# Final two output chunks merged into one norm tail, with start-up ordering, PE warm-up length and projection bank changes

A Trainium2 kernel in Tile, reviewed for correctness before it was run.

## The reference

~~~python
import jax
import jax.numpy as jnp
from jax import lax
import numpy as np
D_MODEL = 1024
BATCH = 1
SEQ = 512
DEPTH = 2
HEAD_DIM = 64
N_HEADS = D_MODEL // HEAD_DIM
SB_HEADS = N_HEADS // 2
NSA_HEADS = N_HEADS - SB_HEADS
NSA_KV_GROUPS = 2
FOX_HEADS = N_HEADS
CMP_LEN = 32
CMP_STRIDE = 16
SEL_LEN = 64
SEL_TOP = 16
WINDOW = 512
N_BRANCH = 3
Q_BLOCK = 128
ROPE_THETA = 500000.0
ROT_DIM = HEAD_DIM // 4
D_FF = 256 * ((8 * D_MODEL // 3 + 255) // 256)
CONV_WIDTH = 3
NORM_EPS = 1e-6
N_EVEN = (DEPTH + 1) // 2
N_ODD = DEPTH // 2
SB_W = SB_HEADS * HEAD_DIM
NSA_QW = NSA_HEADS * HEAD_DIM
NSA_KVW = NSA_KV_GROUPS * HEAD_DIM
EVEN_SPLITS = (SB_W, SB_W, SB_W, NSA_QW) + (NSA_KVW,) * 6 + (NSA_HEADS * N_BRANCH,)
EVEN_IN = sum(EVEN_SPLITS)
FOX_W = FOX_HEADS * HEAD_DIM
ODD_SPLITS = (FOX_W, FOX_W, FOX_W, FOX_HEADS)
ODD_IN = sum(ODD_SPLITS)
kernel_name = 'hybrid_stickbreak_nsa_fox_convffn'
def rmsnorm(x, g):
    x32 = x.astype(jnp.float32)
    y = x32 * lax.rsqrt(jnp.mean(x32 * x32, axis=-1, keepdims=True) + NORM_EPS)
    return y.astype(x.dtype) * g
def split_cols(h, sizes):
    offs = np.cumsum(sizes)[:-1].tolist()
    return jnp.split(h, offs, axis=-1)
def partial_rope(x, pos):
    half = ROT_DIM // 2
    inv_freq = ROPE_THETA ** (-(jnp.arange(half, dtype=jnp.float32) * 2.0 / ROT_DIM))
    ang = pos[:, None] * inv_freq[None, :]
    cos = jnp.cos(ang)[None, :, None, :].astype(x.dtype)
    sin = jnp.sin(ang)[None, :, None, :].astype(x.dtype)
    x1 = x[..., :half]
    x2 = x[..., half:ROT_DIM]
    return jnp.concatenate([x1 * cos - x2 * sin, x1 * sin + x2 * cos, x[..., ROT_DIM:]], axis=-1)
def masked_softmax(s, mask):
    s = jnp.where(mask, s, -jnp.inf)
    m = jnp.max(s, axis=-1, keepdims=True)
    m = jnp.where(jnp.isfinite(m), m, 0.0)
    e = jnp.where(mask, jnp.exp(s - m), 0.0)
    d = jnp.sum(e, axis=-1, keepdims=True)
    return e / jnp.where(d > 0, d, 1.0)
def sweep_query_blocks(fn, seq):
    out = lax.map(fn, jnp.arange(seq // Q_BLOCK))
    nb, bsz, q, nh, dh = out.shape
    return jnp.moveaxis(out, 0, 1).reshape(bsz, nb * q, nh, dh)
def stick_breaking_attention(q, k, v):
    bsz, seq, nh, dh = q.shape
    scale = dh ** -0.5
    kpos = jnp.arange(seq)
    def block(i):
        q0 = i * Q_BLOCK
        qb = lax.dynamic_slice_in_dim(q, q0, Q_BLOCK, axis=1)
        tpos = q0 + jnp.arange(Q_BLOCK)
        z = jnp.einsum('bqhd,bshd->bhqs', qb, k, preferred_element_type=jnp.float32) * scale
        mask = kpos[None, :] < tpos[:, None]
        log_keep = jnp.where(mask, jax.nn.log_sigmoid(-z), 0.0)
        after = lax.cumsum(log_keep, axis=3, reverse=True) - log_keep
        a = jnp.where(mask, jnp.exp(jax.nn.log_sigmoid(z) + after), 0.0)
        return jnp.einsum('bhqs,bshd->bqhd', a.astype(v.dtype), v)
    return sweep_query_blocks(block, seq)
def forgetting_attention(q, k, v, log_f):
    bsz, seq, nh, dh = q.shape
    scale = dh ** -0.5
    kpos = jnp.arange(seq)
    cum = jnp.transpose(jnp.cumsum(log_f, axis=1), (0, 2, 1))
    def block(i):
        q0 = i * Q_BLOCK
        qb = lax.dynamic_slice_in_dim(q, q0, Q_BLOCK, axis=1)
        cq = lax.dynamic_slice_in_dim(cum, q0, Q_BLOCK, axis=2)
        tpos = q0 + jnp.arange(Q_BLOCK)
        s = jnp.einsum('bqhd,bshd->bhqs', qb, k, preferred_element_type=jnp.float32) * scale
        s = s + (cq[..., :, None] - cum[..., None, :])
        p = masked_softmax(s, kpos[None, :] <= tpos[:, None])
        return jnp.einsum('bhqs,bshd->bqhd', p.astype(v.dtype), v)
    return sweep_query_blocks(block, seq)
def nsa_attention(q, k_cmp, v_cmp, k_slc, v_slc, k_win, v_win, gates, pos_k, pos_v, w_ck, w_cv):
    bsz, seq, nh, dh = q.shape
    ng = k_cmp.shape[2]
    rep = nh // ng
    scale = dh ** -0.5
    n_cmp = (seq - CMP_LEN) // CMP_STRIDE + 1
    c_start = jnp.arange(n_cmp) * CMP_STRIDE
    cidx = c_start[:, None] + jnp.arange(CMP_LEN)[None, :]
    def compress(t, pe, w):
        blocks = t[:, cidx] + pe[None, None, :, None, :]
        blocks = jnp.moveaxis(blocks, 3, 2).reshape(bsz, n_cmp, ng, CMP_LEN * dh)
        return blocks @ w
    cmp_end = c_start + CMP_LEN - 1
    kc = partial_rope(compress(k_cmp, pos_k, w_ck), cmp_end.astype(jnp.float32))
    vc = compress(v_cmp, pos_v, w_cv)
    n_sel = seq // SEL_LEN
    top = min(SEL_TOP, n_sel)
    ks = k_slc.reshape(bsz, n_sel, SEL_LEN, ng, dh).transpose(0, 3, 1, 2, 4)
    vs = v_slc.reshape(bsz, n_sel, SEL_LEN, ng, dh).transpose(0, 3, 1, 2, 4)
    sel_start = jnp.arange(n_sel) * SEL_LEN
    overlap = (c_start[:, None] < sel_start[None, :] + SEL_LEN) & (c_start[:, None] + CMP_LEN > sel_start[None, :])
    cmp_to_sel = overlap.astype(jnp.float32)
    blk = jnp.arange(n_sel)
    bi = jnp.arange(bsz)[:, None, None, None]
    gi = jnp.arange(ng)[None, :, None, None]
    kw = jnp.pad(k_win, ((0, 0), (WINDOW, 0), (0, 0), (0, 0)))
    vw = jnp.pad(v_win, ((0, 0), (WINDOW, 0), (0, 0), (0, 0)))
    def block(i):
        q0 = i * Q_BLOCK
        tpos = q0 + jnp.arange(Q_BLOCK)
        qb = lax.dynamic_slice_in_dim(q, q0, Q_BLOCK, axis=1).reshape(bsz, Q_BLOCK, ng, rep, dh)
        sc = jnp.einsum('bqgrd,bcgd->bgrqc', qb, kc, preferred_element_type=jnp.float32) * scale
        pc = masked_softmax(sc, cmp_end[None, :] <= tpos[:, None])
        o_cmp = jnp.einsum('bgrqc,bcgd->bqgrd', pc.astype(vc.dtype), vc)
        imp = jnp.einsum('bgrqc,cn->bgqn', pc, cmp_to_sel)
        cur = tpos // SEL_LEN
        causal = blk[None, :] <= cur[:, None]
        forced = (blk[None, :] == 0) | (blk[None, :] == cur[:, None]) | (blk[None, :] == cur[:, None] - 1)
        score = jnp.where(causal, jnp.where(forced, jnp.inf, imp), -jnp.inf)
        top_val, top_idx = lax.top_k(score, top)
        sel_ok = top_val > -jnp.inf
        kg = ks[bi, gi, top_idx]
        vg = vs[bi, gi, top_idx]
        kpos = top_idx[..., None] * SEL_LEN + jnp.arange(SEL_LEN)
        smask = sel_ok[..., None] & (kpos <= tpos[None, None, :, None, None])
        ss = jnp.einsum('bqgrd,bgqnld->bgrqnl', qb, kg, preferred_element_type=jnp.float32) * scale
        ps = masked_softmax(ss.reshape(bsz, ng, rep, Q_BLOCK, top * SEL_LEN),
                            smask.reshape(bsz, ng, 1, Q_BLOCK, top * SEL_LEN))
        ps = ps.reshape(bsz, ng, rep, Q_BLOCK, top, SEL_LEN)
        o_slc = jnp.einsum('bgrqnl,bgqnld->bqgrd', ps.astype(vg.dtype), vg)
        kwb = lax.dynamic_slice_in_dim(kw, q0, Q_BLOCK + WINDOW, axis=1)
        vwb = lax.dynamic_slice_in_dim(vw, q0, Q_BLOCK + WINDOW, axis=1)
        wpos = q0 - WINDOW + jnp.arange(Q_BLOCK + WINDOW)
        wmask = (wpos[None, :] >= 0) & (wpos[None, :] <= tpos[:, None]) & (wpos[None, :] > tpos[:, None] - WINDOW)
        sw = jnp.einsum('bqgrd,bkgd->bgrqk', qb, kwb, preferred_element_type=jnp.float32) * scale
        pw = masked_softmax(sw, wmask)
        o_win = jnp.einsum('bgrqk,bkgd->bqgrd', pw.astype(vwb.dtype), vwb)
        gb = lax.dynamic_slice_in_dim(gates, q0, Q_BLOCK, axis=1).reshape(bsz, Q_BLOCK, ng, rep, N_BRANCH)
        o = gb[..., 0:1] * o_cmp + gb[..., 1:2] * o_slc + gb[..., 2:3] * o_win
        return o.reshape(bsz, Q_BLOCK, nh, dh)
    return sweep_query_blocks(block, seq)
def even_mixer(h, w_in, pos_k, pos_v, w_ck, w_cv, w_out):
    bsz, seq, _ = h.shape
    sq, sk, sv, nq, kc, vc, ksl, vsl, kwn, vwn, g = split_cols(h @ w_in, EVEN_SPLITS)
    pos = jnp.arange(seq, dtype=jnp.float32)
    def heads(t):
        return t.reshape(bsz, seq, -1, HEAD_DIM)
    o_sb = stick_breaking_attention(heads(sq), heads(sk), heads(sv))
    o_nsa = nsa_attention(partial_rope(heads(nq), pos), heads(kc), heads(vc),
                          partial_rope(heads(ksl), pos), heads(vsl),
                          partial_rope(heads(kwn), pos), heads(vwn),
                          jax.nn.sigmoid(g.reshape(bsz, seq, NSA_HEADS, N_BRANCH)),
                          pos_k, pos_v, w_ck, w_cv)
    o = jnp.concatenate([o_sb.reshape(bsz, seq, SB_W), o_nsa.reshape(bsz, seq, NSA_QW)], axis=-1)
    return o @ w_out
def odd_mixer(h, w_in, b_f, w_out):
    bsz, seq, _ = h.shape
    q, k, v, f = split_cols(h @ w_in, ODD_SPLITS)
    log_f = jax.nn.log_sigmoid((f + b_f).astype(jnp.float32))
    o = forgetting_attention(q.reshape(bsz, seq, FOX_HEADS, HEAD_DIM),
                             k.reshape(bsz, seq, FOX_HEADS, HEAD_DIM),
                             v.reshape(bsz, seq, FOX_HEADS, HEAD_DIM), log_f)
    return o.reshape(bsz, seq, FOX_W) @ w_out
def conv_glu_ffn(h, w_in, conv_w, conv_b, w_out):
    a, b = jnp.split(h @ w_in, 2, axis=-1)
    taps = conv_w[:, None, :]
    a = lax.conv_general_dilated(a, taps, window_strides=(1,), padding=[(CONV_WIDTH - 1, 0)],
                                 dimension_numbers=('NWC', 'WIO', 'NWC'),
                                 feature_group_count=a.shape[-1]) + conv_b
    return (jax.nn.silu(a) * b) @ w_out
def setup_inputs(seed: int = 0) -> dict:
    key = jax.random.key(seed)
    k = jax.random.split(key, 17)
    def nrm(kk, shape, scale):
        return jax.random.normal(kk, shape, jnp.float32) * scale
    d = D_MODEL
    lc = CMP_LEN * HEAD_DIM
    return {
        'x': nrm(k[0], (BATCH, SEQ, d), 1.0),
        'attn_norm': 1.0 + nrm(k[1], (DEPTH, d), 0.02),
        'ffn_norm': 1.0 + nrm(k[2], (DEPTH, d), 0.02),
        'ev_w_in': nrm(k[3], (N_EVEN, d, EVEN_IN), d ** -0.5),
        'ev_cmp_pos_k': nrm(k[4], (N_EVEN, CMP_LEN, HEAD_DIM), 0.2),
        'ev_cmp_pos_v': nrm(k[5], (N_EVEN, CMP_LEN, HEAD_DIM), 0.2),
        'ev_cmp_w_k': nrm(k[6], (N_EVEN, lc, HEAD_DIM), lc ** -0.5),
        'ev_cmp_w_v': nrm(k[7], (N_EVEN, lc, HEAD_DIM), lc ** -0.5),
        'ev_w_out': nrm(k[8], (N_EVEN, SB_W + NSA_QW, d), (SB_W + NSA_QW) ** -0.5),
        'od_w_in': nrm(k[9], (N_ODD, d, ODD_IN), d ** -0.5),
        'od_b_f': 2.0 + nrm(k[10], (N_ODD, FOX_HEADS), 0.5),
        'od_w_out': nrm(k[11], (N_ODD, FOX_W, d), FOX_W ** -0.5),
        'ffn_w_in': nrm(k[12], (DEPTH, d, 2 * D_FF), d ** -0.5),
        'ffn_conv_w': nrm(k[13], (DEPTH, CONV_WIDTH, D_FF), CONV_WIDTH ** -0.5),
        'ffn_conv_b': nrm(k[14], (DEPTH, D_FF), 0.02),
        'ffn_w_out': nrm(k[15], (DEPTH, D_FF, d), D_FF ** -0.5),
        'final_norm': 1.0 + nrm(k[16], (d,), 0.02),
    }
def reference(x, attn_norm, ffn_norm, ev_w_in, ev_cmp_pos_k, ev_cmp_pos_v, ev_cmp_w_k, ev_cmp_w_v,
              ev_w_out, od_w_in, od_b_f, od_w_out, ffn_w_in, ffn_conv_w, ffn_conv_b, ffn_w_out,
              final_norm):
    for layer in range(DEPTH):
        h = rmsnorm(x, attn_norm[layer])
        if layer % 2 == 0:
            e = layer // 2
            x = x + even_mixer(h, ev_w_in[e], ev_cmp_pos_k[e], ev_cmp_pos_v[e],
                               ev_cmp_w_k[e], ev_cmp_w_v[e], ev_w_out[e])
        else:
            o = layer // 2
            x = x + odd_mixer(h, od_w_in[o], od_b_f[o], od_w_out[o])
        x = x + conv_glu_ffn(rmsnorm(x, ffn_norm[layer]), ffn_w_in[layer], ffn_conv_w[layer],
                             ffn_conv_b[layer], ffn_w_out[layer])
    return rmsnorm(x, final_norm)
_drawn_inputs = setup_inputs
def setup_inputs(seed=0):
    import zlib
    import numpy as np
    out = dict(_drawn_inputs(seed))
    spreads = {}
    factors = {'attn_norm': 3.165,
     'ffn_norm': 2.782,
     'ev_cmp_pos_k': 8.0,
     'ffn_conv_b': 4.187,
     'final_norm': 2.864}
    for name, (base, spread) in spreads.items():
        noise = np.random.default_rng([zlib.crc32(name.encode()), seed]).standard_normal(out[name].shape)
        drawn = base * np.exp(spread * noise) if base else spread * noise
        out[name] = jnp.asarray(drawn.astype(out[name].dtype))
    for name, factor in factors.items():
        out[name] = (out[name] * factor).astype(out[name].dtype)
    return out
~~~

## The kernel before

This version passed the check below.

Parts that the change does not touch are left out, as marked.

~~~python
from contextlib import ExitStack
import numpy as np
import concourse.bass as bass
import concourse.tile as tile
from concourse import mybir
from concourse._compat import with_exitstack
F32 = mybir.dt.float32
F32R = mybir.dt.float32r
BF = mybir.dt.bfloat16
AF = mybir.ActivationFunctionType
ALU = mybir.AluOpType
AX = mybir.AxisListType
PSUM = bass.MemoryType.PSUM
P = 128
SEQ = 512
D = 1024
NK = D // P
NF = 22
NB = SEQ // P
NEG = -1.0e30
EPS = 1e-6
POFF = ({0: 0, 1: 512, 3: 896, 2: 1024}, {2: 1280, 0: 1536, 1: 2048, 3: 2432})
TGRP = (((0, 0),), ((0, 1), (0, 3)), ((0, 2), (1, 2)), ((1, 0),), ((1, 1), (1, 3)))
EOFF = [0, 128, 384, 768]
NPERM = [0, 4, 1, 5, 2, 6, 3, 7]
class Fill:
    def __init__(self):
        self.q = []
    def add(self, *gens):
        self.q.extend([g, False] for g in gens)
    def _start(self, n):
        for it in self.q[:n]:
            if not it[1]:
# ... lines 34 to 51 left out
def pipeline(pairs, fill, steps):
    p1 = p2 = None
    for n, h in enumerate(list(pairs) + [None, None]):
# ... lines 55 to 67 left out
        if p1 is not None:
            seq.append(lambda: p1.T(2))
        if h is not None:
            seq.append(lambda: h.N(0))
        if p1 is not None:
            seq += [lambda: p1.T(3), lambda: p1.T(4)]
        f = steps(n)
        done = 0
        for m, a in enumerate(seq):
            a()
            want = f * (m + 1) // len(seq)
            fill.step(want - done)
            done = want
        p2, p1 = p1, h
@with_exitstack
def trunk(ctx, tc, A):
    nc = tc.nc
    pe, act, dve, pool, sp = nc.tensor, nc.scalar, nc.vector, nc.gpsimd, nc.sync
    EP = ctx.enter_context
    cp = EP(tc.tile_pool(name="cp", bufs=1))
    xp = EP(tc.tile_pool(name="xp", bufs=1))
    wp = EP(tc.tile_pool(name="wp", bufs=2))
    pp = EP(tc.tile_pool(name="pp", bufs=2, space=PSUM))
    def mm(out, l, r, st, sp_):
        pe.matmul(out, l, r, start=st, stop=sp_)
    def s_banks():
        return pp.tile([P, 2, SEQ], F32, tag="s", bufs=2, name="s")
    def s_bank():
        return s_banks()[:, 0]
    def table(last=None):
        if last is None:
            return act.preload_act_table_set("natural_log_exp_and_others").ins
        with tc.issue_after(last):
            return act.preload_act_table_set("natural_log_exp_and_others").ins
    silu = []
    X, XX = [], []
    def load_x(first=False):
        X.clear()
        XX.clear()
        for c in range(0, NK, 2):
            t = xp.tile([P, 2, SEQ], F32, tag=f"x{c // 2}", name=f"x{c // 2}")
            XX.append(t)
            for h in range(2):
                (act if first and c + h in (0, 2) else sp).dma_start(t[:, h], A["x"][c + h])
                X.append(t[:, h])
    def spare(n, shape, name, dt=F32):
        return xp.tile(shape, dt, tag=f"x{n}", name=name)
    XH = [xp.tile([P, SEQ], F32R, name=f"xh{c}") for c in range(NK)]
    XL = [xp.tile([P, SEQ], F32R, name=f"xl{c}") for c in range(NK)]
    ng = cp.tile([P, 5, NK], F32, name="ng")
    rstd = cp.tile([P, SEQ], F32, name="rstd")
    rtok = cp.tile([P, NB], F32, name="rtok")
    ident = cp.tile([P, P], F32, name="ident")
    maskb = cp.tile([P, 2, 2, P], BF, name="maskb")
    mk = cp.tile([P, SEQ], F32, name="mk")
    ones = cp.tile([P, P], F32, name="ones")
    conv = cp.tile([P, 2, NF, 4], F32, name="conv")
    mask32 = wp.tile([P, 2, 2, P], F32, tag="sq", bufs=2, name="mask32")
    def load_consts():
        for t, n in ((ones, "ones"), (ident, "ident"), (mask32, "mask2"), (mk, "mk"), (conv, "conv")):
            sp.dma_start(t, A[n])
        pool.tensor_copy(maskb, mask32)
    def warm():
        z = cp.tile([P, SEQ], BF, name="zero")
        pool.memset(z, 0.0)
        ps = pp.tile([P, SEQ], F32, tag="t", bufs=1, name="t")
        for n in range(8):
            mm(ps, z[:, 0:P], z, n == 0, n == 7)
    def weights(src, shape, alloc=None, pieces=1):
        w = wp.tile(shape, F32, tag="wraw", bufs=2, name="wraw")
        if pieces > 1:
            h = wp.tile(shape, F32R, tag="whi", bufs=2, name="whi")
            l = wp.tile(shape, F32R, tag="wlo", bufs=2, name="wlo")
            n = shape[1] // pieces
            for c in range(0, shape[1], n):
                sp.dma_start(w[:, c:c + n], src[:, c:c + n])
            return h, l, w
        sp.dma_start(w, src)
        if alloc is not None:
            h, l = alloc(shape)
        else:
            h = wp.tile(shape, F32R, tag="whi", bufs=2, name="whi")
            l = wp.tile(shape, F32R, tag="wlo", bufs=2, name="wlo")
# ... lines 151 to 153 left out
    def unit(src, use, ps=None, hl=None):
        h, l = weights(src, [P, NK, P]) if hl is None else hl
        yield
        ps = pp.tile([P, SEQ], F32, tag="mm", bufs=2, name="mm") if ps is None else ps()
        for k in range(NK):
            mm(ps, h[:, k], XH[k], k == 0, False)
            mm(ps, l[:, k], XH[k], False, False)
            mm(ps, h[:, k], XL[k], False, k == NK - 1)
            if k == NK - 1:
                use(ps)
            yield
    def vgroup(srcs, n, use, allocs=(None, None)):
        ws = [weights(s, [P, NK // 2, n], a) for s, a in zip(srcs, allocs)]
        yield
        for tb in range(NB):
            t = slice(tb * P, tb * P + P)
            ps = pp.tile([P, SEQ], F32, tag="mm", bufs=2, name="mm")
            for k in range(NK):
                h, l = ws[k // 4]
                o = ps[:, 0:n]
                mm(o, XH[k][:, t], h[:, k % 4], k == 0, False)
                mm(o, XH[k][:, t], l[:, k % 4], False, False)
                mm(o, XL[k][:, t], h[:, k % 4], False, k == NK - 1)
                if k == NK - 1:
                    use(tb, ps)
                if k % 2 == 1:
                    yield
    ACC = [None]
    def squares(c, eng=pool):
        sq = wp.tile([P, SEQ], F32, tag="sq", bufs=2, name="sq")
        act.activation(sq, X[c], AF.Square)
        if c == 0:
            ACC[0] = cp.tile([P, SEQ], F32, tag="acc", name="acc")
            eng.tensor_copy(ACC[0], sq)
        else:
            eng.tensor_add(ACC[0], ACC[0], sq)
    def feed(c, layer):
        scale_x(c, layer)
        squares(c)
    def scale_x(c, layer):
        g = ng[:, layer, c:c + 1]
        act.activation(XH[c], X[c], AF.Copy, scale=g)
        dve.scalar_tensor_tensor(XL[c], X[c], g, XH[c].bitcast(F32), op0=ALU.mult, op1=ALU.subtract)
    eps = cp.tile([P, 1], F32, name="eps")
    pool.memset(eps, EPS)
    def inv_sqrt(r, ss, n):
        t = wp.tile([P, SEQ], F32, tag="sq", bufs=2, name="rs_t")
        u = wp.tile([P, SEQ], F32, tag="sq", bufs=2, name="rs_u")
        t, u = t[:, :n], u[:, :n]
        dve.tensor_scalar(t, ss, 1.0 / D, EPS, op0=ALU.mult, op1=ALU.add)
        act.activation(u, ss, AF.Ln, bias=eps, scale=1.0 / D)
        act.activation(r, u, AF.Exp, scale=-0.5)
        dve.tensor_mul(u, r, r)
        dve.scalar_tensor_tensor(u, t, -0.5, u, op0=ALU.mult, op1=ALU.mult)
        dve.scalar_tensor_tensor(r, u, 1.5, r, op0=ALU.add, op1=ALU.mult)
    def finish(srcs, oh, ol):
        n = len(oh)
        m = NK - 1
        ws = [weights(src, [P, kn, P]) for src, kn in srcs]
        hw = [(h[:, k], l[:, k]) for (h, l), (_, kn) in zip(ws, srcs) for k in range(kn)]
        parts = (slice(0, 320), slice(320, SEQ))
        st = s_banks()
        pss, sqs = [], []
        def products(b, ks):
            t = parts[b]
            w = t.stop - t.start
            if b == len(pss):
                pss.append(pp.tile([P, SEQ], F32, tag="mm", bufs=2, name="mm"))
            ps = pss[b][:, 0:w]
            for k in ks:
                h, l = hw[k]
                mm(ps, h, oh[k][:, t], k == 0, False)
                mm(ps, l, oh[k][:, t], False, False)
                mm(ps, h, ol[k][:, t], False, k == n - 1)
        def square(b):
            t = parts[b]
            w = t.stop - t.start
            dve.tensor_add(X[m][:, t], X[m][:, t], pss[b][:, 0:w])
            sq = wp.tile([P, SEQ], F32, tag="sq2", bufs=2, name="sq")
            act.activation(sq[:, 0:w], X[m][:, t], AF.Square)
            sqs.append(sq[:, 0:w])
        def out(b):
            t = parts[b]
            w = t.stop - t.start
            inv_sqrt(rstd[:, t], st[:, b, 0:w], w)
            for c in (0, 2, 1, 4, 3, 6, 5):
                (pool if c in (1, 3, 5) else dve).tensor_mul(X[c][:, t], X[c][:, t], rstd[:, t])
            dve.scalar_tensor_tensor(X[m][:, t], X[m][:, t], ng[:, 4, m:m + 1], rstd[:, t], op0=ALU.mult, op1=ALU.mult)
            for c in range(0, NK, 2):
                (act if c in (0, 4) else sp).dma_start(A["out"][c:c + 2, :, t].rearrange("c p s -> p c s"), XX[c // 2][:, :, t])
        products(0, range(n))
        square(0)
        products(1, range(4))
        for b in range(2):
            mm(st[:, b, 0:parts[b].stop - parts[b].start], ones, ACC[0][:, parts[b]], True, False)
        mm(st[:, 0, 0:320], ones, sqs[0], False, True)
        products(1, range(4, n))
        out(0)
        square(1)
        mm(st[:, 1, 0:192], ones, sqs[1], False, True)
        out(1)
    def norm_stats(tok):
        st = s_banks()
        ps, ps2 = st[:, 0], st[:, 1]
        mm(ps, ones, ACC[0], True, True)
        inv_sqrt(rstd, ps, SEQ)
        if tok:
            for tb in range(NB):
                mm(ps2[:, tb:tb + 1], ACC[0][:, tb * P:tb * P + P], ones[:, 0:1], True, True)
            inv_sqrt(rtok, ps2[:, :NB], NB)
    def evac(qp, ps, scale, tag, bufs):
        f = qp.tile([P, SEQ], F32, tag=tag, bufs=bufs, name=tag)
        if scale == 1.0:
            dve.tensor_mul(f, ps, rstd)
        else:
            dve.scalar_tensor_tensor(f, ps, scale, rstd, op0=ALU.mult, op1=ALU.mult)
        return f
    def put_v(vt, h0, nh, tb, ps, c0):
        src = ps[:, c0:c0 + nh * 64].rearrange("p (h d) -> p h d", d=64)
        act.activation(vt[:, h0:h0 + nh, tb], src, AF.Copy, scale=rtok[:, tb:tb + 1])
    HALF = (slice(0, 64), slice(64, 128))
    class Pair:
        def __init__(self, ap, q, k, vt, vh, get_o, first, last, bias=None, gate=None, extra=None, done=None):
            self.__dict__.update(locals())
            self.started = False
        def start(self):
            if self.started:
                return
            self.started = True
            self.q, self.k = self.q(), self.k()
            if self.bias is not None:
                self.bias = self.bias()
            self.e = self.ap.tile([P, 2, 1280], F32, tag="e", bufs=2, name="e")
            self.nm = self.ap.tile([P, 2, NB], F32, tag="nm", bufs=2, name="nm")
            self.dn = self.ap.tile([P, 2, NB], F32, tag="dn", bufs=2, name="dn")
        def scores(self, ii, more):
            self.start()
            ps = s_banks()
            for i in ii:
# ... lines 293 to 295 left out
                for hd, r in enumerate(HALF):
                    mm(ps[:, hd, o:o + w], self.q[r, t], self.k[r, 0:w], True, more is None)
                if more is not None:
                    for hd, r in enumerate(HALF):
                        more(ps[:, hd, o:o + w], r, i)
            return ps
        def S(self, ii):
            ps = self.scores(ii, None)
            for i in reversed(ii):
                w = P * (i + 1)
                o = EOFF[i] - EOFF[ii[0]]
                for hd in range(2):
                    ei = self.e[:, hd, EOFF[i]:EOFF[i] + w]
                    nm, dn = self.nm[:, hd, i:i + 1], self.dn[:, hd, i:i + 1]
                    add = mk[:, 384 - P * i:512] if self.bias is None else self.bias[:, hd, EOFF[i]:EOFF[i] + w]
                    dve.tensor_tensor_reduce(ei, ps[:, hd, o:o + w], add, scale=-1.0, scalar=3.0e38,
                                             op0=ALU.add, op1=ALU.min, accum_out=nm)
                    act.activation(ei, ei, AF.Exp, bias=nm, scale=-1.0, accum_out=dn)
            if self.extra is not None and 0 in ii:
                self.extra.S()
        def N(self, b):
# ... lines 317 to 324 left out
        def T(self, n):
            if n == 0:
                self.ph = self.ap.tile([P, 2560], F32, tag="ph", bufs=1, name="ph")
            ps = pp.tile([P, SEQ], F32, tag="t", bufs=1, name="t")
# ... lines 329 to 345 left out
    class SbPair(Pair):
        def S(self, ii):
# ... lines 348 to 354 left out
            lt = self.ap.tile([P, 2, SEQ], F32, tag="lt", bufs=2, name="lt")
# ... lines 356 to 367 left out
        def N(self, b):
            pass
    def out_pair(of, oh, ol):
        act.copy(oh, of)
        dve.tensor_sub(ol, of, oh.bitcast(F32))
    def proj(m, srcs, oh, ol, use=None, ready=None):
# ... lines 374 to 378 left out
        ps = pp.tile([P, SEQ], F32, tag="mm", bufs=2, name="mm")
# ... lines 380 to 391 left out
    def layer0():
        with ExitStack() as es:
            qp = es.enter_context(tc.tile_pool(name="qp0", bufs=2))
            ap = es.enter_context(tc.tile_pool(name="ap0", bufs=2))
            c0 = es.enter_context(tc.tile_pool(name="c0", bufs=1))
            rc = c0.tile([P, SEQ], F32, tag="rc", name="rc")
            rs = c0.tile([P, SEQ], F32, tag="rs", name="rs")
            OH = [c0.tile([P, SEQ], F32R, name=f"oh{c}") for c in range(4)]
            OL = [c0.tile([P, SEQ], F32R, name=f"ol{c}") for c in range(4)]
            def o_tiles(c):
                if c >= 4 and c % 2 == 0:
                    t = ap.tile([P, 4, SEQ], F32R, tag="vtA" if c == 4 else "vtB", bufs=1, name=f"o{c}")
                    for d in range(2):
                        OH.append(t[:, d])
                        OL.append(t[:, 2 + d])
                return OH[c], OL[c]
            gates = c0.tile([P, NB, 24], F32, name="gates")
            gate = c0.tile([P, 3, 8, NB], F32, name="gate")
            Q, K, VT = {}, {}, {}
            def rope(f):
                s = ap.tile([P, SEQ], F32, tag="swp", bufs=1, name="swp")
                pool.memset(s, 0.0)
                for b in (0, 64):
                    sp.dma_start(s[b:b + 8], f[b + 8:b + 16])
                    sp.dma_start(s[b + 8:b + 16], f[b:b + 8])
                u = ap.tile([P, SEQ], F32, tag="rp", bufs=1, name="rp")
                dve.tensor_mul(u, s, rs)
                dve.tensor_mul(f, f, rc)
                dve.tensor_add(f, f, u)
            def q_use(key, rp):
                def use(ps):
                    f = evac(qp, ps, 0.125, "q", 3)
                    if rp:
                        rope(f)
                    Q[key] = f
                return use
            def k_use(key, rp):
                def use(ps):
                    f = evac(qp, ps, 1.0, "k", 3)
                    if rp:
                        rope(f)
                    K[key] = f
                return use
            def v_use(key, j):
                def use(tb, ps):
                    if tb == 0:
                        tag = "vn" if key == "n" else "vt" + "AB"[key]
                        VT["new"] = ap.tile([P, 4, NB, 64], F32, tag=tag, bufs=1, name="vt")
                    put_v(VT["new"], 0, 4, tb, ps, 0)
                    act.activation(gates[:, tb, 8 * j:8 * j + 8], ps[:, 256:264], AF.Exp, scale=nrt[:, tb:tb + 1])
                    if tb == NB - 1:
                        VT[key] = VT["new"]
                return use
            U = A["wu0"]
            v_own = (lambda sh: (ap.tile(sh, F32R, tag="vhi", bufs=1, name="vhi"), ap.tile(sh, F32R, tag="vlo", bufs=1, name="vlo")), None)
            v_sp = [lambda sh, n=n: (spare(2 * n, sh, "vhi", F32R), spare(2 * n + 1, sh, "vlo", F32R)) for n in range(2)]
            def wv(g):
                a = A[f"wv0_{g}"]
                return [a[0], a[1]]
            OF = {}
            def new_o():
                o = pp.tile([P, SEQ], F32, tag="o", bufs=1, name="o")
                return o
            def pair_done(c):
                def done(o):
                    out_pair(o, *o_tiles(c))
                    OF[c] = True
                return done
            nrt = c0.tile([P, NB], F32, name="nrt")
            cm = c0.tile([P, NB, 32], F32, name="cm")
            cv = c0.tile([P, NB], F32, name="cv")
            fl = Fill()
            h, l, w = weights(U[0], [P, NK, P], pieces=4)
            load_x(True)
            act.dma_start(ng, A["ng"])
            table()
            warm()
            for c in range(NK):
                if c % 2 == 0:
                    k = slice(c, c + 2)
                    act.copy(h[:, k], w[:, k])
                    dve.tensor_sub(l[:, k], w[:, k], h[:, k].bitcast(F32))
                scale_x(c, 0)
            early = []
            def early_bank():
                if not early:
                    early.append(s_banks())
                early.append(True)
                return early[0][:, len(early) - 2]
            fl.add(unit(U[0], q_use(0, False), hl=(h, l)), unit(U[4], k_use(0, False)),
                   unit(U[1], q_use(1, False), early_bank), unit(U[5], k_use(1, False), early_bank),
                   vgroup(wv(0), 264, v_use(0, 0), v_sp))
            fl._start(2)
            load_consts()
            for c in range(NK):
                squares(c, dve)
            fl.step(NK - 1)
            norm_stats(True)
            dve.tensor_scalar(nrt, rtok, -1.0, None, op0=ALU.mult)
            sp.dma_start(rc, A["ropec"])
            sp.dma_start(rs, A["ropes"])
            sp.dma_start(cm, A["cmask"])
            sp.dma_start(cv, A["cvalid"])
            fl.all()
            T2 = {}
            def c_use(key):
                def use(ps):
                    f = evac(qp, ps, 1.0, "k", 3)
                    t2 = spare(0 if key == "k" else 3, [P, 2, SEQ], "t2")
                    for g in range(2):
                        sp.dma_start(t2[0:64, g], f[g * 64:g * 64 + 64])
                        sp.dma_start(t2[64:128, g, 0:SEQ - 1], f[g * 64:g * 64 + 64, 1:SEQ])
                    pt = c0.tile([P, 16], F32, name="pos" + key)
                    sp.dma_start(pt, A["pos" + key])
                    wc = spare(1, [P, 16, 64], "wc")
                    sp.dma_start(wc, A["wc" + key])
                    gt = spare(2, [P, 16, 2, 31], "gt")
                    for g in range(2):
# ... lines 510 to 514 left out
                    T2[key] = (gt, wc)
                return use
            def compress(key):
                yield
                gt, wc = T2[key]
                ps2 = pp.tile([P, SEQ], F32, tag="mm", bufs=2, name="mm")
                for lp in range(16):
                    gg = gt[:, lp].rearrange("p g c -> p (g c)")
                    if key == "k":
                        mm(ps2[0:64, 0:62], wc[:, lp], gg, lp == 0, lp == 15)
                    else:
                        mm(ps2[0:62, 0:64], gg, wc[:, lp], lp == 0, lp == 15)
                if key == "k":
                    kc = c0.tile([64, 2, 31], F32, name="kc")
                    dve.tensor_copy(kc.rearrange("p g c -> p (g c)"), ps2[0:64, 0:62])
                    ks = c0.tile([64, 62], F32, name="ks")
                    pool.memset(ks, 0.0)
                    kcf = kc.rearrange("p g c -> p (g c)")
                    sp.dma_start(ks[0:8], kcf[8:16])
                    sp.dma_start(ks[8:16], kcf[0:8])
                    tab = c0.tile([64, 2, 62], F32, name="ctab")
                    sp.dma_start(tab, A["ctab"])
                    dve.tensor_mul(kcf, kcf, tab[:, 0])
                    dve.tensor_mul(ks, ks, tab[:, 1])
                    dve.tensor_add(kcf, kcf, ks)
                    bd = c0.tile([P, 2, 32], F32, name="bd")
                    pool.memset(bd, 0.0)
                    for g in range(2):
                        sp.dma_start(bd[g * 64:g * 64 + 64, g, 0:31], kc[:, g])
                    T2["bd"] = bd
                else:
                    vc = c0.tile([64, 2, 64], F32R, name="vc")
                    act.copy(vc[0:62, 0], ps2[0:62, 0:64])
                    dve.tensor_sub(vc[0:62, 1], ps2[0:62, 0:64], vc[0:62, 0].bitcast(F32))
                    vz = c0.tile([P, 2, P], F32R, name="vz")
                    pool.memset(vz.bitcast(F32), 0.0)
                    for g in range(2):
                        c = slice(64 * g, 64 * g + 64)
                        for r, b in ((g * 32, 0), (64 + g * 32, 0), (g * 32, 1)):
                            sp.dma_start(vz[r:r + 31, b, c].bitcast(F32), vc[g * 31:g * 31 + 31, b].bitcast(F32))
                    T2["vz"] = vz
                yield
# ... lines 557 to 562 left out
            class Cmp:
                def __init__(self, p):
                    self.p = p
                def S(self):
# ... lines 567 to 572 left out
                    s = ap.tile([P, NB, 2, 32], F32, tag="cs", bufs=1, name="cs")
                    m = ap.tile([P, NB, 2], F32, tag="cmx", bufs=1, name="cmx")
# ... lines 575 to 585 left out
                def T(self):
                    pt = pp.tile([P, SEQ], F32, tag="t", bufs=1, name="t")
                    for i in range(NB):
                        pe.transpose(pt[0:64, i * P:i * P + P], self.s[:, i].rearrange("p h c -> p (h c)"), ident)
                    pc = ap.tile([P, SEQ], F32R, tag="pc", bufs=1, name="pc")
# ... lines 591 to 593 left out
            def nsa_pairs(p):
# ... lines 595 to 603 left out
                for b, key in ((1, "s"), (2, "w")):
                    yield Pair(ap, lambda: fl.get(Q, ("n", p)), lambda key=key: fl.get(K, key), lambda: fl.get(VT, "n"),
                               2 * (b - 1), first_o if b == 1 else (lambda: box[0]), False, b == 2,
                               gate=gate[:, b, 2 * p:2 * p + 2], extra=cmp if b == 1 else None,
                               done=pair_done(4 + p) if b == 2 else None)
            qk = lambda p: (unit(U[p], q_use(p, False)), unit(U[4 + p], k_use(p, False)))
            fl.add(*qk(2), vgroup(wv(1), 264, v_use(1, 1), v_own), *qk(3),
                   unit(U[12], c_use("k")), unit(U[13], c_use("v")), unit(U[8], q_use(("n", 0), True)),
                   unit(U[14], k_use("s", True)), compress("k"), compress("v"),
                   unit(U[15], k_use("w", True)), vgroup(wv(2), 264, v_use("n", 2), v_own))
            pairs = [SbPair(ap, lambda p=p: fl.get(Q, p), lambda p=p: fl.get(K, p), lambda p=p: fl.get(VT, p // 2),
                            2 * (p % 2), new_o, True, True, done=pair_done(p)) for p in range(4)]
            pairs += [h for p in range(4) for h in nsa_pairs(p)]
            part = lambda m: proj(m, [(A["wo0"][m][:, 0:4], 4)], OH[:4], OL[:4], ready=lambda: 3 in OF)
            nq = lambda p: unit(U[8 + p], q_use(("n", p), True))
            def mid():
                make_gates()
                load_x()
                yield
                yield
            fl.add(nq(1), mid(), part(0), part(1), nq(2), part(2), part(3), nq(3), part(4), part(5), part(6), part(7))
            pipeline(pairs, fl, lambda n: 28 if n < 4 else 6)
            fl.all()
            fl.add(*[proj(m, [(A["wo0"][m][:, 4:8], 4)], OH[4:], OL[4:], lambda m: feed(m, 1)) for m in range(NK)])
            fl.all()
    layer0()
    def ffn(layer, nl, final):
        with ExitStack() as es:
            fp = es.enter_context(tc.tile_pool(name=f"fp{layer}", bufs=2))
            fl = Fill()
            for half in range(2):
                GH, GL = [], []
                def pair(c):
                    cw = conv[:, layer, c]
                    box = []
                    def use_a(ps):
                        a = fp.tile([P, SEQ], F32, tag="a", bufs=2, name="a")
                        t = fp.tile([P, SEQ], F32, tag="tt", bufs=2, name="tt")
                        box.append(t)
                        dve.tensor_mul(a, ps, rstd)
                        act.activation(t, a, AF.Identity, bias=cw[:, 3:4], scale=cw[:, 2:3])
                        dve.scalar_tensor_tensor(t[:, 2:], a[:, :SEQ - 2], cw[:, 0:1], t[:, 2:], op0=ALU.mult, op1=ALU.add)
                        dve.scalar_tensor_tensor(t[:, 1:], a[:, :SEQ - 1], cw[:, 1:2], t[:, 1:], op0=ALU.mult, op1=ALU.add)
                        silu.append(act.activation(t, t, AF.Silu).ins)
                    def use_b(ps):
                        b = fp.tile([P, SEQ], F32, tag="b", bufs=2, name="b")
                        dve.tensor_mul(b, ps, rstd)
                        dve.tensor_mul(b, b, box[0])
                        gh = fp.tile([P, SEQ], F32R, tag="gh", bufs=14, name="gh")
                        gl = fp.tile([P, SEQ], F32R, tag="gl", bufs=14, name="gl")
                        act.copy(gh, b)
                        dve.tensor_sub(gl, b, gh.bitcast(F32))
                        GH.append(gh)
                        GL.append(gl)
                    return unit(A["wfi"][layer, 2 * c], use_a), unit(A["wfi"][layer, 2 * c + 1], use_b)
                for c in range(11 * half, 11 * half + 11):
                    fl.add(*pair(c))
                if not half:
                    fl.step(NK - 1)
                    norm_stats(False)
                fl.all()
                if half:
                    table(silu[-1])
                src = lambda m: [(A["wfo6"][layer, m, half], 6), (A["wfo5"][layer, m, half], 5)]
                use = (final if final else lambda m: feed(m, nl)) if half else None
                if half and final:
                    fl.add(*[proj(m, src(m), GH, GL, use) for m in range(NK - 1)])
                    fl.all()
                    finish(src(NK - 1), GH, GL)
                    return
                fl.add(*[proj(m, src(m), GH, GL, use) for m in range(NK)])
                fl.all()
    ffn(0, 2, None)
    def layer1():
        with ExitStack() as es:
            qp = es.enter_context(tc.tile_pool(name="qp1", bufs=2))
            ap = es.enter_context(tc.tile_pool(name="ap1", bufs=2))
            c1 = es.enter_context(tc.tile_pool(name="c1", bufs=1))
            OH = [c1.tile([P, SEQ], F32R, name=f"oh{c}") for c in range(NK - 1)]
            OL = [c1.tile([P, SEQ], F32R, name=f"ol{c}") for c in range(NK - 1)]
            def o_tiles(c):
                if c == NK - 1:
                    OH.append(c1.tile([P, SEQ], F32R, tag="lf", name="oh7"))
                    OL.append(c1.tile([P, SEQ], F32R, tag="uo", name="ol7"))
                return OH[c], OL[c]
            bf = c1.tile([P, 16], F32, name="bf")
            sp.dma_start(bf, A["bf"])
            dp = es.enter_context(tc.tile_pool(name="dp", bufs=1, space=bass.MemoryType.DRAM))
            cd = dp.tile([16, SEQ], F32, name="cd")
            lf = c1.tile([P, NB, 16], F32, tag="lf", name="lf")
            uo = c1.tile([P, SEQ], F32, tag="uo", name="uo")
            sp.dma_start(uo, A["uo"])
            Q, K, VT = {}, {}, {}
            U = A["wu1"]
            def q_use(key):
                def use(ps):
                    Q[key] = evac(qp, ps, 0.125, "q", 3)
                return use
            def k_use(key):
                def use(ps):
                    K[key] = evac(qp, ps, 1.0, "k", 3)
                return use
            def v_use(g):
                def use(tb, ps):
                    if tb == 0:
                        VT["new"] = ap.tile([P, 4, NB, 64], F32, tag="vt", bufs=2, name="vt")
# ... lines 710 to 712 left out
                    if g == 0:
                        y = c1.tile([P, 16], F32, name="fy")
                        ab = c1.tile([P, 16], F32, name="fab")
                        dve.scalar_tensor_tensor(y, ps[:, 256:272], rtok[:, tb:tb + 1], bf, op0=ALU.mult, op1=ALU.add)
                        act.activation(ab, y, AF.Abs)
                        act.activation(ab, ab, AF.Exp, scale=-1.0)
                        act.activation(ab, ab, AF.Ln, bias=1.0)
                        dve.tensor_scalar(y, y, 0.0, None, op0=ALU.min)
                        dve.tensor_sub(lf[:, tb], y, ab)
                    put_v(vt, 0, 4, tb, ps, 0)
                return use
            def wv(g):
                a = A[f"wv1_{g}"]
                return [a[0], a[1]]
            def cums():
                ps = s_bank()
                for tb in range(NB):
                    mm(ps[0:16, tb * P:SEQ], lf[:, tb], uo[:, 0:SEQ - tb * P], tb == 0, tb == NB - 1)
                cs = wp.tile([16, SEQ], F32, tag="sq", bufs=2, name="csum")
                act.activation(cs, ps[0:16], AF.Copy, scale=-1.0)
                sp.dma_start(cd, cs)
            CB = {}
            def gates(p):
                cb = ap.tile([P, 2, 1280], F32, tag="cb", bufs=2, name="cb")
                for i in reversed(range(NB)):
                    w = P * (i + 1)
                    sp.dma_start(cb[:, :, EOFF[i]:EOFF[i] + w],
                                 cd[2 * p:2 * p + 2, 0:w].unsqueeze(0).to_broadcast([P, 2, w]))
                    d = cb[:, :, EOFF[i] + w - P:EOFF[i] + w]
                    pool.tensor_tensor(d, d, mk[:, 384:512].unsqueeze(1).to_broadcast([P, 2, P]), op=ALU.add)
                CB[p] = cb
            fl = Fill()
            v_l1 = lambda sh: tuple(ap.tile([P, NK // 2, 272], F32R, tag=t, bufs=1, name=t)[:, :, 0:sh[2]] for t in ("vhi", "vlo"))
            fl.add(unit(U[0], q_use(0)), vgroup(wv(0), 272, v_use(0), (v_l1, None)), unit(U[8], k_use(0)),
                   unit(U[1], q_use(1)), unit(U[9], k_use(1)))
            fl.step(NK - 1)
            norm_stats(True)
            fl.get(VT, 0)
            fl.step(2)
            cums()
            gates(0)
            fl.all()
            OF = {}
            def new_o():
                o = pp.tile([P, SEQ], F32, tag="o", bufs=1, name="o")
                return o
            def pair_done(c):
                def done(o):
                    out_pair(o, *o_tiles(c))
                    OF[c] = True
                return done
            part = lambda m: proj(m, [(A["wo1"][m][:, 0:4], 4)], OH[:4], OL[:4], ready=lambda: 3 in OF)
            qk = lambda p: (unit(U[p], q_use(p)), unit(U[8 + p], k_use(p)))
            vg = lambda g: vgroup(wv(g), 256, v_use(g), (v_l1, None))
            fl.add(*qk(2), vg(1), *qk(3), *qk(4), vg(2), *qk(5), *qk(6), vg(3), *qk(7))
            fl.add(*[part(m) for m in range(NK)])
            pairs = [Pair(ap, lambda p=p: fl.get(Q, p), lambda p=p: fl.get(K, p), lambda p=p: fl.get(VT, p // 2),
                          2 * (p % 2), new_o, True, True, bias=lambda p=p: bias(p), done=pair_done(p)) for p in range(8)]
            def bias(p):
                if p < 7:
                    gates(p + 1)
                return CB.pop(p)
            pipeline(pairs, fl, lambda n: 22)
            fl.all()
            fl.add(*[proj(m, [(A["wo1"][m][:, 4:8], 4)], OH[4:], OL[4:], lambda m: feed(m, 3)) for m in range(NK)])
            fl.all()
    layer1()
    def last(m):
        squares(m)
        act.activation(X[m], X[m], AF.Copy, scale=ng[:, 4, m:m + 1])
    ffn(1, 4, last)
def _units(w):
# ... lines 785 to 789 left out
def _consts():
    f = np.float32
    inv = (f(500000.0) ** (-(np.arange(8, dtype=f) * f(2.0) / f(16)))).astype(f)
    def rope(pos):
        ang = (pos.astype(f)[:, None] * inv[None, :]).astype(f)
        c, s = np.cos(ang).astype(f), np.sin(ang).astype(f)
        C = np.ones((64, len(pos)), f)
        S = np.zeros((64, len(pos)), f)
# ... lines 798 to 800 left out
    C, S = rope(np.arange(SEQ))
    c2, s2 = rope(np.arange(31) * 16 + 31)
    q = np.arange(P)
    tok = np.arange(SEQ).reshape(NB, P).T
    end = np.append(np.arange(31) * 16 + 31, 10 ** 6)
    cmask = np.where(end[None, None, :] <= tok[:, :, None], 0.0, NEG).astype(f)
    tri = np.where(q[None, :] < q[:, None], 0.0, NEG).astype(f)
# ... lines 808 to 853 left out
def kernel(**inputs):
# ... lines 855 to 858 left out
    A = {n: nc.dram_tensor(n, a.shape, mybir.dt.from_np(a.dtype), kind="ExternalInput").ap() for n, a in arrays.items()}
    A["out"] = nc.dram_tensor("out", (NK, P, SEQ), F32, kind="ExternalOutput").ap()
# ... lines 861 to 865 left out
~~~

## The change

The tail of the last FFN now keeps two output chunks, 6 and 7, for `finish`. Their products for both column parts run back to back, so the PE stays busy while the first part's RMS statistics are computed, and the last square and statistics chain gets high priority. At the start, the norm gains load before `x`, the warm-up burst is longer and a third unit's weights are prefetched. Layer 1's first projection accumulates in an `s` bank, leaving the `mm` banks free.

~~~diff
--- before.py
+++ after.py
@@ -130,10 +130,10 @@
     def warm():
         z = cp.tile([P, SEQ], BF, name="zero")
         pool.memset(z, 0.0)
         ps = pp.tile([P, SEQ], F32, tag="t", bufs=1, name="t")
-        for n in range(8):
-            mm(ps, z[:, 0:P], z, n == 0, n == 7)
+        for n in range(12):
+            mm(ps, z[:, 0:P], z, n == 0, n == 11)
     def weights(src, shape, alloc=None, pieces=1):
         w = wp.tile(shape, F32, tag="wraw", bufs=2, name="wraw")
         if pieces > 1:
             h = wp.tile(shape, F32R, tag="whi", bufs=2, name="whi")
@@ -205,54 +205,64 @@
         act.activation(r, u, AF.Exp, scale=-0.5)
         dve.tensor_mul(u, r, r)
         dve.scalar_tensor_tensor(u, t, -0.5, u, op0=ALU.mult, op1=ALU.mult)
         dve.scalar_tensor_tensor(r, u, 1.5, r, op0=ALU.add, op1=ALU.mult)
-    def finish(srcs, oh, ol):
+    def finish(fp, src, oh, ol):
         n = len(oh)
-        m = NK - 1
-        ws = [weights(src, [P, kn, P]) for src, kn in srcs]
-        hw = [(h[:, k], l[:, k]) for (h, l), (_, kn) in zip(ws, srcs) for k in range(kn)]
+        ms = (NK - 2, NK - 1)
+        hw = {}
+        for m in ms:
+            own = lambda sh: tuple(fp.tile(sh, F32R, tag=f"{t}{sh[1]}", bufs=1, name=t) for t in ("fh", "fl"))
+            ws = [(weights(a, [P, kn, P], own if m == ms[0] else None), kn) for a, kn in src(m)]
+            hw[m] = [(h[:, k], l[:, k]) for (h, l), kn in ws for k in range(kn)]
         parts = (slice(0, 320), slice(320, SEQ))
+        width = (320, 192)
         st = s_banks()
-        pss, sqs = [], []
-        def products(b, ks):
+        def products(m, b, ps, ks):
+            for k in ks:
+                h, l = hw[m][k]
+                o, t = ps[:, 0:width[b]], parts[b]
+                mm(o, h, oh[k][:, t], k == 0, False)
+                mm(o, l, oh[k][:, t], False, False)
+                mm(o, h, ol[k][:, t], False, k == n - 1)
+        def square(m, b, ps):
+            t, w = parts[b], width[b]
+            dve.tensor_add(X[m][:, t], X[m][:, t], ps[:, 0:w])
+            sq = wp.tile([P, SEQ], F32, tag="sq2", bufs=4, name="sq")
+            act.activation(sq[:, 0:w], X[m][:, t], AF.Square)
+            return sq[:, 0:w]
+        def scale(b, cs):
             t = parts[b]
-            w = t.stop - t.start
-            if b == len(pss):
-                pss.append(pp.tile([P, SEQ], F32, tag="mm", bufs=2, name="mm"))
-            ps = pss[b][:, 0:w]
-            for k in ks:
-                h, l = hw[k]
-                mm(ps, h, oh[k][:, t], k == 0, False)
-                mm(ps, l, oh[k][:, t], False, False)
-                mm(ps, h, ol[k][:, t], False, k == n - 1)
-        def square(b):
-            t = parts[b]
-            w = t.stop - t.start
-            dve.tensor_add(X[m][:, t], X[m][:, t], pss[b][:, 0:w])
-            sq = wp.tile([P, SEQ], F32, tag="sq2", bufs=2, name="sq")
-            act.activation(sq[:, 0:w], X[m][:, t], AF.Square)
-            sqs.append(sq[:, 0:w])
-        def out(b):
-            t = parts[b]
-            w = t.stop - t.start
-            inv_sqrt(rstd[:, t], st[:, b, 0:w], w)
-            for c in (0, 2, 1, 4, 3, 6, 5):
-                (pool if c in (1, 3, 5) else dve).tensor_mul(X[c][:, t], X[c][:, t], rstd[:, t])
-            dve.scalar_tensor_tensor(X[m][:, t], X[m][:, t], ng[:, 4, m:m + 1], rstd[:, t], op0=ALU.mult, op1=ALU.mult)
-            for c in range(0, NK, 2):
-                (act if c in (0, 4) else sp).dma_start(A["out"][c:c + 2, :, t].rearrange("c p s -> p c s"), XX[c // 2][:, :, t])
-        products(0, range(n))
-        square(0)
-        products(1, range(4))
+            for c in cs:
+                if c in ms:
+                    dve.scalar_tensor_tensor(X[c][:, t], X[c][:, t], ng[:, 4, c:c + 1], rstd[:, t], op0=ALU.mult, op1=ALU.mult)
+                else:
+                    dve.tensor_mul(X[c][:, t], X[c][:, t], rstd[:, t])
+                if c % 2 == 1:
+                    (act if c in (1, 5) else sp).dma_start(A["out"][c - 1:c + 1, :, t].rearrange("c p s -> p c s"), XX[c // 2][:, :, t])
+        sqs = {}
         for b in range(2):
-            mm(st[:, b, 0:parts[b].stop - parts[b].start], ones, ACC[0][:, parts[b]], True, False)
-        mm(st[:, 0, 0:320], ones, sqs[0], False, True)
-        products(1, range(4, n))
-        out(0)
-        square(1)
-        mm(st[:, 1, 0:192], ones, sqs[1], False, True)
-        out(1)
+            for m in ms:
+                ps = pp.tile([P, SEQ], F32, tag="mm", bufs=2, name="mm")
+                products(m, b, ps, range(n))
+                if b == 1 and m == ms[1]:
+                    with tc.high_priority():
+                        sqs[m, b] = square(m, b, ps)
+                else:
+                    sqs[m, b] = square(m, b, ps)
+                if b == 0 and m == ms[0]:
+                    for b2 in range(2):
+                        mm(st[:, b2, 0:width[b2]], ones, ACC[0][:, parts[b2]], True, False)
+                if b == 1 and m == ms[0]:
+                    for m2 in ms:
+                        mm(st[:, 0, 0:320], ones, sqs[m2, 0], False, m2 == ms[1])
+                    inv_sqrt(rstd[:, parts[0]], st[:, 0, 0:320], 320)
+        with tc.high_priority():
+            for m2 in ms:
+                mm(st[:, 1, 0:192], ones, sqs[m2, 1], False, m2 == ms[1])
+            inv_sqrt(rstd[:, parts[1]], st[:, 1, 0:192], 192)
+        scale(0, range(NK))
+        scale(1, range(NK))
     def norm_stats(tok):
         st = s_banks()
         ps, ps2 = st[:, 0], st[:, 1]
         mm(ps, ones, ACC[0], True, True)
@@ -461,10 +471,10 @@
             cm = c0.tile([P, NB, 32], F32, name="cm")
             cv = c0.tile([P, NB], F32, name="cv")
             fl = Fill()
             h, l, w = weights(U[0], [P, NK, P], pieces=4)
+            act.dma_start(ng, A["ng"])
             load_x(True)
-            act.dma_start(ng, A["ng"])
             table()
             warm()
             for c in range(NK):
                 if c % 2 == 0:
@@ -485,8 +495,9 @@
             load_consts()
             for c in range(NK):
                 squares(c, dve)
             fl.step(NK - 1)
+            fl._start(3)
             norm_stats(True)
             dve.tensor_scalar(nrt, rtok, -1.0, None, op0=ALU.mult)
             sp.dma_start(rc, A["ropec"])
             sp.dma_start(rs, A["ropes"])
@@ -666,11 +677,11 @@
                     table(silu[-1])
                 src = lambda m: [(A["wfo6"][layer, m, half], 6), (A["wfo5"][layer, m, half], 5)]
                 use = (final if final else lambda m: feed(m, nl)) if half else None
                 if half and final:
-                    fl.add(*[proj(m, src(m), GH, GL, use) for m in range(NK - 1)])
+                    fl.add(*[proj(m, src(m), GH, GL, use) for m in range(NK - 2)])
                     fl.all()
-                    finish(src(NK - 1), GH, GL)
+                    finish(fp, src, GH, GL)
                     return
                 fl.add(*[proj(m, src(m), GH, GL, use) for m in range(NK)])
                 fl.all()
     ffn(0, 2, None)
@@ -742,9 +753,9 @@
                     pool.tensor_tensor(d, d, mk[:, 384:512].unsqueeze(1).to_broadcast([P, 2, P]), op=ALU.add)
                 CB[p] = cb
             fl = Fill()
             v_l1 = lambda sh: tuple(ap.tile([P, NK // 2, 272], F32R, tag=t, bufs=1, name=t)[:, :, 0:sh[2]] for t in ("vhi", "vlo"))
-            fl.add(unit(U[0], q_use(0)), vgroup(wv(0), 272, v_use(0), (v_l1, None)), unit(U[8], k_use(0)),
+            fl.add(unit(U[0], q_use(0), s_bank), vgroup(wv(0), 272, v_use(0), (v_l1, None)), unit(U[8], k_use(0)),
                    unit(U[1], q_use(1)), unit(U[9], k_use(1)))
             fl.step(NK - 1)
             norm_stats(True)
             fl.get(VT, 0)
~~~

## The check

The check is the build for the chip, then a run in the instruction-level simulator with its race detector on. The run must end, and the outputs must be finite and agree with the reference within bounds. The ways it can end:

A. it passes
B. a data race: two accesses to the same memory (SBUF, PSUM or DRAM) that nothing orders, a PSUM bank conflict among them
C. a semaphore race: a wait that different increments can meet, or an increment or clear that is not ordered with a wait and can change what the wait sees
D. deadlock or hang: instructions wait on each other for ever, whether the build finds the cycle, the simulator stops, or the run times out
E. NaN or inf turns up in an output or on the way
F. wrong values: finite, but they differ from the reference by more than the check allows
G. a read of memory that was never written or still holds another tile's data, or an access out of bounds
H. the build refuses the kernel: no space, an operand or instruction that the hardware rules do not allow, or a check of the builder such as low-precision accumulation
I. the chip stops the program with an error

## The review, before the run

**SBUF space (least trusted).** `sq2` goes from `bufs=2` to `bufs=4` in `wp`, which is open for the whole kernel, so every phase pays 4096 B more per partition.
- `cp` is about 10144 B.
- `xp` is 4×4224 + 16×2048 = 49664 B.
- `wp` is 4096 + 3×8704 + 8192 = 38400 B. The common base is therefore 98208 B.
- Layer 1 adds `qp1` 12288, `ap1` 68224 and `c1` 32960, giving 211680 B.
- Layer 0 adds about 112224 B, giving 210432 B.
- The last FFN adds 69632 B plus 11264 B for `fh6/fl6/fh5/fl5`, giving 179104 B.

The Trainium skill's SBUF page gives 224 KiB less 16 KiB of descriptor scratch, 212992 B. Layer 1 fits with about 1.3 KB left. An unseen tile in the omitted lines could break this, but the shown tiles account for every name used.

**PSUM space.** `s` takes 2×2 banks, `mm` 2, `t` 1 and `o` 1, which is eight. No tag is added.

**Statistics groups.** `st[:, 0]` and `st[:, 1]` are separate 2 KiB banks. Each is opened once by the `ACC[0]` matmul with `True, False`. Each then receives two squares, and stop is set only at `m2 == ms[1]`. No second start hits either bank, so the written-bits survive the product matmuls in the `mm` banks. `inv_sqrt` reads each bank after its stop.

**Coverage of the sum.** `proj` now runs for `range(NK - 2)`, so `last` puts squares 0–5 into `ACC`. `finish` adds 6 and 7 for both parts, so all eight chunks are counted once. Chunks 0–5 already carry the gain from `last` and get only `rstd`. Chunks 6 and 7 get `ng[:, 4, c]` and `rstd` in one operation. The gain is applied exactly once.

**Slots in `finish`.** Four `mm` tiles rotate over two slots, each freed by the `tensor_add` in `square`. The four `sq2` tiles have four slots, so a high-priority square never waits for one. The two `inv_sqrt` calls share the two `sq` slots. The second waits for the first's `t` and `u`, and the first depends on nothing in the second. Chunk 6 has its own weight tiles. Chunk 7 takes `whi`/`wlo` after the drained `proj` calls.

**High priority.** It changes scheduling order only. The squares still depend on their products, the statistics on the squares and `rstd` on the statistics. No dependency cycle arises.

**Output.** The DMA is issued at odd `c`, after `c - 1` and `c` are scaled. It reads `XX[c // 2]`, which holds exactly that pair. The two parts, 0:320 and 320:512, are disjoint in X, `rstd` and `out`. All 4×2 pieces are written.

**Uninitialised reads.** `sq[:, 0:w]`, `ps[:, 0:width[b]]` and the `st` slices are read only over the widths written.

**`fl._start(3)`.** After seven steps `U[0]` still has k = 7 left, so the third entry is `U[1]`. Its `whi`/`wlo` need the slots of `U[0]`, whose last matmuls are traced later. Those matmuls need only XH, XL and the already converted weights, not `U[1]`, so the slots free. The scheduler may pass other ready ACT and DVE work ahead of the waiting conversions.

**Layer 1 `s_bank`.** `U[0]` takes one `s` slot and `norm_stats` the other. `cums` needs one of the two again, after `fl.get(VT, 0)` has driven `U[0]` through its `evac`. That evacuation needs the finished bank, `rstd` and a free `q` slot, none of which waits for `cums`, so there is no circular wait. `unit` calls `ps()`, and `early_bank` already passed a slice the same way.

**Small edits.** The warm-up stops at `n == 11` of twelve. Moving the `ng` DMA earlier keeps its dependency with `scale_x`. Tile supplies all semaphores; no count is written by hand.

**Numerics.** Only the order of the fp32 square sum changes, and it still runs through the `ones` matmul.

Chances: A 82%, B 2%, C 1%, D 4%, E 1%, F 2%, G 1%, H 6%, I 1%.
Forecast: A.

## The result

The version passed the check.

## An earlier try

An earlier version of this change deadlocked:

~~~text
DeadlockException: Deadlock detected!
Tile whi_9864 (needed by I-9866, InstTensorCopy from kernel.py::151) is waiting for a slot of tag 'whi' (without tag= or offset=, a tile's tag is its name) of pool 'wp' (bufs=2); all of that tag's slots are held by whi_9852, whi_9858.
If the tiles on a line above must be live at the same time, raise bufs= for their tag or give some of them another tag.
  line 871, in kernel: with tile.TileContext(nc) as tc:
~~~

From that version to this one:

~~~diff
--- before.py
+++ after.py
@@ -200,24 +200,25 @@
         t = wp.tile([P, SEQ], F32, tag="sq", bufs=2, name="rs_t")
         u = wp.tile([P, SEQ], F32, tag="sq", bufs=2, name="rs_u")
         t, u = t[:, :n], u[:, :n]
         dve.tensor_scalar(t, ss, 1.0 / D, EPS, op0=ALU.mult, op1=ALU.add)
         act.activation(u, ss, AF.Ln, bias=eps, scale=1.0 / D)
         act.activation(r, u, AF.Exp, scale=-0.5)
         dve.tensor_mul(u, r, r)
         dve.scalar_tensor_tensor(u, t, -0.5, u, op0=ALU.mult, op1=ALU.mult)
         dve.scalar_tensor_tensor(r, u, 1.5, r, op0=ALU.add, op1=ALU.mult)
-    def finish(src, oh, ol):
+    def finish(fp, src, oh, ol):
         n = len(oh)
         ms = (NK - 2, NK - 1)
         hw = {}
         for m in ms:
-            ws = [(weights(a, [P, kn, P]), kn) for a, kn in src(m)]
+            own = lambda sh: tuple(fp.tile(sh, F32R, tag=f"{t}{sh[1]}", bufs=1, name=t) for t in ("fh", "fl"))
+            ws = [(weights(a, [P, kn, P], own if m == ms[0] else None), kn) for a, kn in src(m)]
             hw[m] = [(h[:, k], l[:, k]) for (h, l), kn in ws for k in range(kn)]
         parts = (slice(0, 320), slice(320, SEQ))
         width = (320, 192)
         st = s_banks()
         def products(m, b, ps, ks):
             for k in ks:
                 h, l = hw[m][k]
                 o, t = ps[:, 0:width[b]], parts[b]
                 mm(o, h, oh[k][:, t], k == 0, False)
@@ -673,19 +674,19 @@
                     norm_stats(False)
                 fl.all()
                 if half:
                     table(silu[-1])
                 src = lambda m: [(A["wfo6"][layer, m, half], 6), (A["wfo5"][layer, m, half], 5)]
                 use = (final if final else lambda m: feed(m, nl)) if half else None
                 if half and final:
                     fl.add(*[proj(m, src(m), GH, GL, use) for m in range(NK - 2)])
                     fl.all()
-                    finish(src, GH, GL)
+                    finish(fp, src, GH, GL)
                     return
                 fl.add(*[proj(m, src(m), GH, GL, use) for m in range(NK)])
                 fl.all()
     ffn(0, 2, None)
     def layer1():
         with ExitStack() as es:
             qp = es.enter_context(tc.tile_pool(name="qp1", bufs=2))
             ap = es.enter_context(tc.tile_pool(name="ap1", bufs=2))
             c1 = es.enter_context(tc.tile_pool(name="c1", bufs=1))
~~~

## Which parts matter

Each of these was run through the same check:

- the change without its part at lines 134 to 135 (from `for n in range(8):`) of the kernel before: passed the check
- the change without its part at lines 465 to 466 (from `load_x(True)`) of the kernel before: passed the check

## Why

**Weight slots in `finish`: the place that decides.** Tags `whi` and `wlo` have `bufs=2`. `src(m)` gives two weight pieces, of 6 and 5 chunks, so two output chunks need four high and four low tiles. The loop `for m in ms:` makes all four `weights` calls before the first product.

The earlier try took all four pairs from `wp`. In code order the two `whi` tiles of m = 6 come first and fill both slots. The third `whi`, the first of m = 7, comes after them. The products then follow as (m, b) = (6, 0), (7, 0), (6, 1), (7, 1). The tiles of m = 6 are free only after product (6, 1), but product (7, 0) stands earlier and needs the third tile.

Product (6, 1) cannot slip ahead. Its `mm` tile must be first written after that of (7, 0), since tiles of one tag are first written in code order. So the third `whi` waits for the first, whose last reader waits for (7, 0), which waits for the third `whi`. The tool message gives the first half: a `whi` tile is waiting and "all of that tag's slots are held by whi_9852, whi_9858". The second half is read from the code.

In this version `own if m == ms[0]` puts m = 6 in pool `fp`. The tag `f"{t}{sh[1]}"` yields `fh6`, `fl6`, `fh5` and `fl5`, one slot each. The two remaining `whi`/`wlo` pairs, for m = 7, need exactly two slots. A tag without `sh[1]` would put both pieces of m = 6 in one slot, and product (6, 0) needs both. The second piece would then wait for the last reader of the first, which is in product (6, 1), later in the code; whether the build would still find an order was not run.

**Counting each chunk once.** `range(NK - 2)` leaves chunks 6 and 7 to `finish`. `last` squares and then scales chunks 0 to 5. `finish` squares 6 and 7 before any gain and applies `ng[:, 4, c:c + 1]` in `scale`. Leaving `range(NK - 1)` in place would add and count chunk 6 twice, giving wrong values (not run).

**Statistics banks.** `st[:, 0]` and `st[:, 1]` are separate banks. Each is opened once by the `ACC[0]` matmul with `True, False`, and both squares add with `False`. A second start there would clear the bank's written-bits, so a square would replace the partial sum (not run).

**Priority.** The high-priority chain still depends on both squares of part 1 and on the `ACC` opening of `st[:, 1]`. The four `mm` tiles share two slots, each freed by the `tensor_add` in `square`. `sq2` has a slot for each of the four squares.

**`fl._start(3)`.** After seven steps `U[0]` still has k = 7 to trace, so the third entry is `U[1]`. Its `weights` wait for the slots of `U[0]`, whose last matmuls need only `XH`, `XL` and converted weights. Nothing on that path waits for `U[1]`.

**Layer 1 `s_bank`.** `U[0]` and `norm_stats` hold the two `s` slots. `cums` comes after `fl.get(VT, 0)`, which drives `U[0]` to its evacuation, and that needs the finished bank, `rstd` and a free `q` slot, none of which waits for `cums`.

**Space.** By the review's sum, layer 1 uses 211680 B of about 208 KiB. The build accepted it.

**What is not settled.** The runs with the warm-up or the `ng` order left out also pass, so neither is needed for the pass. No run isolates `sq2` at four slots, the priority blocks, `_start(3)` or `s_bank`; the pass covers them together, and the account of each one rests on reading.

## On a chip

The pass says nothing about speed, which is what the warm-up length, the priorities and the bank changes serve. By the Trainium skill's "TensorE: Matmul & The Clock Gate", cold 512-column matmuls issued back to back start about 427 ns apart, so eight cover about 3.4 µs and twelve, if the array stayed cold, about 5.1 µs, while the clock's activity window is free-running and the gain may differ from run to run. No chip run is shown.

## The review in hindsight

The forecast was right. The step that decides it, given the earlier try, is "Chunk 6 has its own weight tiles. Chunk 7 takes `whi`/`wlo` after the drained `proj` calls." That is correct, and it covers exactly the place where the earlier version deadlocked.

The flaw is one of weight. The review gives this place two short sentences and no count, and it gives "least trusted" to SBUF space, which it had already closed with a sum. The count was there to make: four `weights` calls before any product, two slots per tag, and the holders of m = 6 still needed by product (6, 1), which comes after (7, 0). It would have shown that without `own if m == ms[0]` the build meets a cycle.

The argument for `_start(3)` was made the right way: it named the holder of the slot, the instruction that releases it, and what that instruction needs. The same form was owed to `finish`. The statement that the shown tiles account for every name used cannot be proved with parts of the code left out; the build shows that the space suffices, not that the sum is exact.

## What to carry to other kernels

When one unit of work becomes two interleaved units, count the tiles live per tag from each tile's first write to its last reader, and compare with `bufs`. If all loads are traced before the first use, every tile stays live until its own last reader, and that reader may sit behind work which needs the tile still waiting. Tiles that must live together need their own tags or more slots, since a tag with one slot holds one tile at a time. When a loop bound moves work into a tail, check that each chunk is still added, squared and scaled exactly once.
